# A change to a kernel

A Trainium2 kernel in raw Bass. Each change is traced through the code before it is run; then its result is given, and at the end why.

## The inputs

From the reference program:

~~~python
D_MODEL = 1024
BATCH = 1
SEQ = 256
DEPTH = 2
N_MIXERS = 2
N_ATTN_LAYERS = (DEPTH + 1) // 2
N_HGRN_LAYERS = DEPTH // 2
ATT_HEADS = 16
ATT_HEAD_DIM = 64
ATT_KV_HEADS = 2
Q_LORA_RANK = 256
IDX_HEADS = 8
IDX_DIM = 128
INDEX_TOPK = 256
Q_BLOCK = 128
ATT_KV_DIM = ATT_KV_HEADS * ATT_HEAD_DIM
ATT_IN_DIM = Q_LORA_RANK + 2 * ATT_KV_DIM + IDX_DIM + IDX_HEADS
HGRN_EXPAND = 128
HGRN_HEADS = D_MODEL // HGRN_EXPAND
HGRN_F_DIM = HGRN_HEADS * HGRN_EXPAND
HGRN_V_DIM = D_MODEL // HGRN_HEADS
HGRN_CHUNK = 64
HGRN_IN_DIM = 2 * HGRN_F_DIM + D_MODEL + D_MODEL
D_FF = -(-8 * D_MODEL // (3 * 256)) * 256
ROPE_THETA = 500000.0
ATT_ROT_DIM = ATT_HEAD_DIM // 4
IDX_ROT_DIM = IDX_DIM // 4
DEEPNORM_ALPHA = (2 * DEPTH) ** 0.25
DEEPNORM_BETA = (8 * DEPTH) ** -0.25
LN_EPS = 1e-5
RMS_EPS = 1e-6
DEPTH_2 = 1
CHUNK = 64
GLA_HEADS = 4
GLA_DK = 128
GLA_DV = 256
GLA_LOWRANK = 16
GLA_GATE_TEMP = 16.0
MLA_HEADS = 8
MLA_Q_LORA = 384
MLA_KV_LORA = 256
MLA_NOPE = 128
def setup_inputs(seed=0):
    out = dict(first_inputs(seed))
    for name, value in second_inputs(seed + 1).items():
        if name != "x":
            out[name + "_2"] = value
    return out
def setup_inputs(seed=0):
    import zlib
    import numpy as np
    out = dict(_drawn_inputs(seed))
    spreads = {}
    factors = {'att_g_cq': 7.5,
     'att_g_ik': 7.673,
     'att_b_ik': 8.0,
     'hgrn_g_norm': 7.647,
     'gla_norm_2': 27.536,
     'q_norm_2': 8.0,
     'kv_norm_2': 8.0,
     'b_gate_2': 8.0,
     'post_mix_norm_2': 3.307,
     'pre_ffn_norm_2': 3.423,
     'post_ffn_norm_2': 17.106,
     'b_a2_2': 3.976}
    for name, (base, spread) in spreads.items():
        noise = np.random.default_rng([zlib.crc32(name.encode()), seed]).standard_normal(out[name].shape)
        drawn = base * np.exp(spread * noise) if base else spread * noise
        out[name] = __import__('jax').numpy.asarray(drawn.astype(out[name].dtype))
    for name, factor in factors.items():
        out[name] = (out[name] * factor).astype(out[name].dtype)
    return out
~~~

## The kernel

This version passes the check below. Parts that the changes do not touch are left out, as marked.

~~~python
import math
import numpy as np
import concourse.bass as bass
from concourse import mybir
from contextlib import ExitStack
F32 = mybir.dt.float32
F32R = mybir.dt.float32r
BF16 = mybir.dt.bfloat16
I32 = mybir.dt.int32
ALU = mybir.AluOpType
ACT = mybir.ActivationFunctionType
AX = mybir.AxisListType
T = 256
D = 1024
P = 128
# ... lines 16 to 27 left out
CH = 64
NCH = T // CH
LEVELS = [128, 64, 32, 16, 8, 4, 2, 1]
MASKED = [0] + LEVELS[2:]
# ... lines 32 to 41 left out
        self.sem, self.n, self.read = sem, 0, {}
    def up(self, k=1):
        self.n += k
        return k
    def now(self):
        return self.n
    def due(self, engine, k=1):
        self.read[id(engine)] = self.read.get(id(engine), 0) + k
        return self.read[id(engine)]
# ... lines 51 to 132 left out
def build(nc, A, out, marks):
    ctx = ExitStack()
    with ctx:
# ... lines 136 to 153 left out
        lmask = sb("lmask", [P, len(MASKED), CH], BF16)
# ... lines 155 to 202 left out
        row_i, col_i, xor_i = (cut(13312 + j * CH, CH).bitcast(I32) for j in range(3))
        row_f, col_f, apart, far, ge = (*(cut(13504 + j * CH, CH) for j in range(4)), cut(13760, 6, CH))
# ... lines 205 to 208 left out
        masked_a = cut(15360, 2, len(MASKED) * CH)
        at_h = cut(16256, 2, 3, P)
# ... lines 211 to 228 left out
        ps = ctx.enter_context(nc.psum_tensor("ps", [P, 8, 512], F32))
# ... lines 230 to 235 left out
        def signals(names):
            return [Signal(sem(n)) for n in names.split()]
        consts, reduced, xt_ps, xt_done, xh_done, x_ready, nh_done, nx_ready = signals(
            "consts reduced xt_ps xt_done xh_done x_ready nh_done nx_ready")
        gains_in = sem("gains_in")
        y0_ps, var_ready, rs_ready, xn_ready, x2_ready, h2_ready = signals(
            "y0_ps var_ready rs_ready xn_ready x2_ready h2_ready")
        gu_ps, tp_ps, hh_done, v0_ps = signals("gu_ps tp_ps hh_done v0_ps")
        numbers, trig_done, reduced_t, trig_t_done = signals("numbers trig_done reduced_t trig_t_done")
        (first_lo,) = signals("first_lo")
        cqh_done, sq_done, ss_ps, rs_cq, iq_ps, iq_done, q_ps, q1_rot, q1_done, kr_done, kis_ready, k_rot = signals(
            "cqh_done sq_done ss_ps rs_cq iq_ps iq_done q_ps q1_rot q1_done kr_done kis_ready k_rot")
        kd_ps, kpad_done, score_ps, scored = signals("kd_ps kpad_done score_ps scored")
        ki_var, ki_rstd, cq_ready, kd_ready, kt_ps, kt_ready = signals(
            "ki_var ki_rstd cq_ready kd_ready kt_ps kt_ready")
        iq_rot, iqt_ps, iqt_done, ix_ps, relu_done, q_copied, taken, best = signals(
            "iq_rot iqt_ps iqt_done ix_ps relu_done q_copied taken best")
        q_rot, qt_ps, qt_done, sel_done = signals("q_rot qt_ps qt_done sel_done")
        lg_ps, lg_free, nmx_ready, p_ready, pn_ready, pt_ps, pts_done, ot_ps, oh_done = signals(
            "lg_ps lg_free nmx_ready p_ready pn_ready pt_ps pts_done ot_ps oh_done")
# ... lines 256 to 263 stand in the diff
        lat_scaled, kx_done, lat_ps, m_a, m_d = signals("lat_scaled kx_done lat_ps m_a m_d")
        FIRST = dict(marks)
        t_wo, t_ffn0, t_hi, t_hx, t_hwo, t_ffn1 = (FIRST[k] for k in ("wo", "ffn0", "hi", "hx", "hwo", "ffn1"))
        t_rest, t_gv, t_gq, t_gk, t_gg, t_gate, t_gwo, t_uq, t_ukv, t_mwo, t_out, t_ffn2 = (FIRST[k] for k in (
            "rest", "gv", "gq", "gk", "gg", "gate", "gwo", "uq", "ukv", "mwo", "out", "ffn2"))
# ... lines 269 to 281 left out
        def hi(act, n):
            act.wait_ge(stage_in[ring(n)], come[n])
            part = slice(0, TW if n else KD * IW)
            nc.scalar.activation(wh[:, ring(n), part], stage[:, ring(n), part], ACT.Copy).then_inc(hi_done, 1)
# ... lines 286 to 290 left out
        def hi_until(act, n):
            while his[0] <= min(n, len(tiles) - 1):
                hi(act, his[0])
                his[0] += 1
        V = nc.vector
# ... lines 296 to 334 left out
        def rows_t(pe, n, t, bank, k_hi, k_lo, start, stop, src=None, halves=(0, 1)):
            low_ready(pe, n)
            s, x = ring(n), slice(t * P, (t + 1) * P)
            high, low = src or (xh, xl)
            for c in halves:
                for k in range(2):
                    o = k * D + c * 512
                    last = mm3(ps[:, bank + c, :], (high[:, k_hi + k, x], low[:, k_lo + k, x]),
                               (wh[:, s, o:o + 512], wl[:, s, o:o + 512]), start and k == 0, stop and k == 1, skip=True)
            return last
        def setup_pool(pool):
# ... lines 346 to 352 left out
            nc.gpsimd.memset(restart[:, 0:T:CH], 0.0)
            nc.gpsimd.memset(mbias[:], 0.0).then_inc(pool_step.sem, pool_step.up())
            pool.wait_ge(pool_step.sem, pool_step.now())
            nc.gpsimd.memset(mbias[0:CH, CH:P], -BIG)
            nc.gpsimd.memset(mbias[0:CH, 2 * P + CH:3 * P], -BIG)
# ... lines 358 to 364 left out
        def setup_pool2(pool):
            nc.gpsimd.iota(row_i, [[0, CH]], base=0, channel_multiplier=1)
            nc.gpsimd.iota(col_i, [[1, CH]], base=0, channel_multiplier=0).then_inc(numbers.sem, numbers.up())
# ... lines 368 to 384 left out
        def step(dve, ins):
            ins.then_inc(dve_step.sem, dve_step.up())
            dve.wait_ge(dve_step.sem, dve_step.now())
        def reduce_angles(dve, x, n, y, width):
            for c in range(2):
                cols = slice(c * width, (c + 1) * width)
                last = V.tensor_scalar(n[:, cols], x[:, cols], 1 / (2 * math.pi), 0.0 if c else 0.25, ALU.mult, ALU.add)
            step(dve, last)
            step(dve, V.tensor_scalar(n, n, MAGIC, MAGIC, ALU.add, ALU.subtract))
            for part in TURN:
                step(dve, V.scalar_tensor_tensor(out=y if part is TURN[-1] else x, in0=n, scalar=-part, in1=x,
                                                 op0=ALU.mult, op1=ALU.add))
            step(dve, V.tensor_scalar(y[:, 0:width], y[:, 0:width], math.pi / 2, None, ALU.add))
# ... lines 398 to 403 left out
        def setup_dve(dve):
# ... lines 405 to 410 left out
            step(dve, V.tensor_copy(f24, pos_i))
            for t in range(2):
                last = V.tensor_scalar(ang24[:, 0, t * 24:(t + 1) * 24], inv24, f24[:, t:t + 1], None, ALU.mult)
            step(dve, last)
            step(dve, V.tensor_copy(ang24[:, 1, :], ang24[:, 0, :]))
# ... lines 416 to 418 left out
        def setup_dve2(dve):
            l0, l1, top = gt[:, 16:24], gt[:, 24:32], lb_x[:, 16:24]
            step(dve, V.tensor_tensor(top, l0, l1, ALU.max))
# ... lines 422 to 424 left out
            step(dve, V.tensor_copy(trig_t[:, 1, :], pos_t))
            step(dve, V.tensor_scalar(trig_t[:, 0, :], trig_t[:, 1, :], inv_t, None, ALU.mult))
            step(dve, V.tensor_copy(trig_t[:, 1, :], trig_t[:, 0, :]))
# ... lines 428 to 436 left out
            for x in (apart, row_f):
                V.tensor_scalar(far, x, float(CH), float(-CH), ALU.is_ge, ALU.mult).then_inc(dve_step.sem, dve_step.up())
                dve.wait_ge(dve_step.sem, dve_step.now())
                V.tensor_tensor(x, x, far, ALU.add).then_inc(dve_step.sem, dve_step.up())
# ... lines 441 to 455 left out
            V.tensor_tensor(top, lb_x[:, 0:8], lb_x[:, 8:16], ALU.add).then_inc(dve_step.sem, dve_step.up())
# ... lines 457 to 463 left out
            V.tensor_tensor(lb, lb_x[:, 0:8], lb_x[:, 8:16], ALU.add).then_inc(dve_step.sem, dve_step.up())
# ... lines 465 to 467 left out
            V.tensor_scalar(one_lb, lb, -1.0, 1.0, ALU.mult, ALU.add).then_inc(dve_step.sem, dve_step.up())
# ... lines 469 to 474 left out
        def setup_x_act(act):
# ... lines 476 to 478 left out
            for c in range(4):
                nc.scalar.activation(two(xh, c), two(x_raw, c), ACT.Copy).then_inc(xh_done.sem, xh_done.up())
        def x_lo(dve, c, src):
            dve.wait_ge(xh_done.sem, xh_done.due(dve))
            V.tensor_tensor(two(xl, c), two(src, c), two(xh, c).bitcast(F32), ALU.subtract
            ).then_inc(x_ready.sem, x_ready.up())
        def rope(engine, step, done, scratch, x, cs, heads, half):
# ... lines 486 to 491 left out
            engine.tensor_tensor(m[3], lo_, sin, ALU.mult).then_inc(step.sem, step.up())
            engine.wait_ge(step.sem, step.now())
            engine.tensor_tensor(lo_, m[0], m[1], ALU.subtract)
            engine.tensor_tensor(up, m[2], m[3], ALU.add).then_inc(done.sem, done.up())
            engine.wait_ge(done.sem, done.now())
        def rope_ps(dve, done, x, cos, sin, half, to, m_ps, m_sb, scale=None):
# ... lines 498 to 505 left out
            step(dve, times(m_sb[1], lo_, sin))
            V.tensor_tensor(to[..., 0:half], m_ps[0], m_sb[0], ALU.subtract)
            V.tensor_tensor(to[..., half:2 * half], m_ps[1], m_sb[1], ALU.add).then_inc(done.sem, done.up())
# ... lines 509 to 517 left out
        def dsa_pe(pe):
            pe.wait_ge(consts.sem, consts.due(pe, 2))
            keep_warm(7, 14)
            for t in range(2):
                x = slice(t * P, (t + 1) * P)
                for k in range(KD):
                    if t == 0 and k == 0:
                        pe.wait_ge(first_lo.sem, 1)
                    if t == 0 and k % 2 == 0:
                        pe.wait_ge(x_ready.sem, x_ready.due(pe))
# ... lines 528 to 620 left out
            pe.wait_ge(x_ready.sem, x_ready.due(pe, 2))
            for j in range(4):
                last = rows_t(pe, t_wo + j, 0, 4, 2 * j, 2 * j, j == 0, j == 3)
            last.then_inc(y0_ps.sem, y0_ps.up())
            for j in range(4):
                rows_t(pe, t_wo + j, 1, 6, 2 * j, 2 * j, j == 0, j == 3).then_inc(used, 1)
                if j == 2:
                    flip_pe(pe, 0, 4, x_res)
        def attend_pe(pe, pairs, logits, weighted):
            def value(i):
                pe.wait_ge(pts_done.sem, pts_done.due(pe))
                if i >= 2:
                    pe.wait_ge(x_ready.sem, x_ready.due(pe))
# ... lines 634 to 654 left out
        def attend_act(act, pairs, scale, outputs):
# ... lines 656 to 666 left out
            for i in range(pairs):
                act.wait_ge(pt_ps.sem, pt_ps.due(act))
                nc.scalar.activation(pts[:, i % 2, :, :], ps[:, 4:6, 0:3 * P], ACT.Copy
# ... lines 670 to 677 left out
        def attend_dve(dve, pairs, scale, bias, outputs):
            def masked(i):
# ... lines 680 to 683 left out
                V.tensor_tensor(x, ps[:, 2 * (i % 2):2 * (i % 2) + 2, 0:3 * P],
                                bias.unsqueeze(1).to_broadcast([P, 2, 3 * P]), ALU.add
# ... lines 686 to 689 left out
                V.tensor_reduce(mx[:, :, 0], x[:, :, 0:P], AX.X, ALU.max)
                V.tensor_reduce(mx[:, :, 1], x[:, :, P:3 * P], AX.X, ALU.max
# ... lines 692 to 720 left out
        def dsa_act(act):
# ... lines 722 to 729 left out
            hi_until(act, 3)
            act.wait_ge(used, 2)
            act.wait_ge(c_in, 16)
            for k in range(2):
                last = nc.scalar.activation(hh[:, 20 + k, :], bank2(0)[:, k, :], ACT.Copy, scale=gt[:, 44 + k:45 + k])
# ... lines 735 to 737 left out
            hi_until(act, 4)
# ... lines 739 to 744 left out
            def index_plain(t):
                act.wait_ge(iq_rot.sem, iq_rot.due(act))
                nc.scalar.activation(iq[:, t, :].rearrange("p (h f) -> p h f", h=IH)[:, :, 2 * IROT:],
                                     heads_of(4 + 2 * t, P)[:, :, 2 * IROT:], ACT.Copy, scale=small[:, 4 + t:5 + t]
                ).then_inc(iq_done.sem, iq_done.up())
            def index_turned(t):
                act.wait_ge(iqt_ps.sem, iqt_ps.due(act))
                for b in range(2):
                    nc.scalar.activation(iqt[:, 4 * b:4 * b + 4, t * P:(t + 1) * P], bank4(4 + 2 * t + b), ACT.Copy
# ... lines 754 to 757 left out
            hi_until(act, 5)
            index_turned(1)
            hi_until(act, 6)
# ... lines 761 to 767 left out
            hi_until(act, 7)
            act.wait_ge(used, 4)
            nc.scalar.activation(kr, bank2(2), ACT.Copy).then_inc(kr_done.sem, kr_done.up())
            act.wait_ge(q_ps.sem, q_ps.due(act))
            for c in range(2):
                last = nc.scalar.activation(q[:, 0, c * 512:(c + 1) * 512], ps[:, 1 + 2 * c, :], ACT.Copy,
# ... lines 774 to 776 left out
            for t in range(2):
                for gr in range(KVH):
                    nc.scalar.activation(kd[:, t, gr, :, :],
                                         kr[:, t, gr * HD:(gr + 1) * HD].unsqueeze(1).to_broadcast([P, 2, HD]), ACT.Copy
                    ).then_inc(kd_ready.sem, kd_ready.up())
            hi_until(act, 8)
            act.wait_ge(q1_rot.sem, q1_rot.due(act))
            nc.scalar.activation(q[:, 1, :].rearrange("p (h f) -> p h f", h=HEADS)[:, :, 2 * ROT:],
                                 heads_of(6, HD)[:, :, 2 * ROT:], ACT.Copy, scale=small[:, 5:6]
            ).then_inc(q1_done.sem, q1_done.up())
            act.wait_ge(kd_ps.sem, kd_ps.due(act))
            for e in range(2):
                last = nc.scalar.activation(kpad[e * HD:(e + 1) * HD, :, e, :], bank2(2)[e * HD:(e + 1) * HD, :, :], ACT.Copy)
            last.then_inc(kpad_done.sem, kpad_done.up())
            for c in range(4):
                act.wait_ge(qt_ps.sem, qt_ps.due(act))
                nc.scalar.activation(two(qt, c), bank2(4 + c), ACT.Copy).then_inc(qt_done.sem, qt_done.up())
            hi_until(act, 10)
            def outputs(i):
                nc.scalar.activation(xh[:, i, :], ps[:, 6 + i % 2, 0:T], ACT.Copy
                ).then_inc(oh_done.sem, oh_done.up())
            attend_act(act, HEADS // 2, HD ** -0.5, outputs)
        def dsa_dve(dve):
# ... lines 800 to 803 left out
            step(dve, last)
# ... lines 805 to 812 left out
            step(dve, last)
            step(dve, V.tensor_tensor(ki, ki, kg[:, 0:1, :].to_broadcast([P, 2, P]), ALU.mult))
            step(dve, V.tensor_tensor(ki, ki, kg[:, 1:2, :].to_broadcast([P, 2, P]), ALU.add))
# ... lines 816 to 842 left out
            step(dve, last)
            dve.wait_ge(kt_ps.sem, kt_ps.due(dve))
            V.tensor_copy(kit, ps[:, 3, P:3 * P]).then_inc(kt_ready.sem, kt_ready.up())
            halves = ((0, P), (P, 3 * P))
            done = [None, None]
            def best_eight(ts):
                found = {}
                for t in ts:
                    if done[t]:
                        dve.wait_ge(taken.sem, done[t])
                    V.max(top8[:, t, :], score[:, halves[t][0]:halves[t][1]]).then_inc(best.sem, best.up())
                    found[t] = best.now()
                for t in ts:
                    x = score[:, halves[t][0]:halves[t][1]]
# ... lines 857 to 881 left out
            step(dve, V.tensor_scalar(mask, score, TAKEN, -BIG, ALU.not_equal, ALU.mult))
# ... lines 883 to 887 left out
            def outputs(i):
                V.tensor_tensor(xl[:, i, :], ps[:, 6 + i % 2, 0:T], xh[:, i, :].bitcast(F32), ALU.subtract
                ).then_inc(x_ready.sem, x_ready.up())
            attend_dve(dve, HEADS // 2, HD ** -0.5, sbias[:], outputs)
        def dsa_pool(pool):
# ... lines 893 to 904 left out
            gp.tensor_tensor(up, m[2], m[3], ALU.add).then_inc(k_rot.sem, k_rot.up())
# ... lines 906 to 923 left out
        def flip_act(act, t, bank):
            for b in range(2):
                act.wait_ge(xt_ps.sem, xt_ps.due(act))
                nc.scalar.activation(xh[:, 4 * b:4 * b + 4, t * P:(t + 1) * P], bank4(bank + b), ACT.Copy
                ).then_inc(xh_done.sem, xh_done.up())
        def flip_dve(dve, t, bank):
            for b in range(2):
# ... lines 931 to 933 left out
                ).then_inc(x_ready.sem, x_ready.up())
# ... lines 935 to 953 left out
        def layer_norm_dve(dve, t, bank, g, b_, gains, done):
            y = ps[:, bank:bank + 2, :]
            V.scalar_tensor_tensor(out=y, in0=wide(x_res[:, t, :]), scalar=ALPHA, in1=y, op0=ALU.mult, op1=ALU.add
# ... lines 957 to 966 left out
            for b in range(2):
                c = slice(b * 512, (b + 1) * 512)
                V.scalar_tensor_tensor(out=x_res[:, t, c], in0=ps[:, bank + b, :], scalar=root_of(t),
                                       in1=gain[b_][:, c], op0=ALU.mult, op1=ALU.add).then_inc(done.sem, done.up())
        def rms_add_dve(dve, t, bank, g, gains, done):
# ... lines 972 to 974 left out
            V.scalar_tensor_tensor(out=var_of(t), in0=mean_of(t), scalar=mean_of(t), in1=var_of(t),
                                   op0=ALU.mult, op1=ALU.add).then_inc(var_ready.sem, var_ready.up())
# ... lines 977 to 981 left out
            for b in range(2):
                x = x_res[:, t, b * 512:(b + 1) * 512]
                V.scalar_tensor_tensor(out=x, in0=ps[:, bank + b, :], scalar=root_of(t), in1=x,
                                       op0=ALU.mult, op1=ALU.add).then_inc(done.sem, done.up())
        def pre_act(act, t, bank):
# ... lines 987 to 996 left out
            for b in range(2):
                nc.scalar.activation(ps[:, bank + b, :], x_res[:, t, b * 512:(b + 1) * 512], ACT.Copy,
# ... lines 999 to 1013 left out
        def ffn_pe(pe, base, G, TP, flip, src=None, after=None):
# ... lines 1015 to 1024 left out
            def turn(p):
                pe.wait_ge(h_mul.sem, mul + 2 * p + 2)
                if p >= 2:
                    pe.wait_ge(h_ready.sem, ready + p - 1)
                for f in range(2):
                    for t in range(2):
                        o = (2 * f + t) * P
                        last = nc.tensor.transpose(ps[:, TP + p % 2, o:o + P], hp[:, p % 2, t, f * P:(f + 1) * P], ident[:])
                last.then_inc(tp_ps.sem, tp_ps.up())
            for i in range(4):
                if i < 2:
                    pe.wait_ge(x_ready.sem, x_ready.due(pe))
# ... lines 1037 to 1046 left out
            for i in range(4):
                if i < 2:
                    pe.wait_ge(x_ready.sem, x_ready.due(pe))
                product(base + i, 1).then_inc(used, 1)
                if i == 2:
                    turn(0)
            for p in range(2, PAIRS):
# ... lines 1054 to 1060 left out
                turn(p - 1)
            def down(j, t, halves=(0, 1)):
                pe.wait_ge(h_ready.sem, ready + j + 1)
                return rows_t(pe, base + NF + j, t, G + 2 - 2 * t, 2 * j, 2 * j, j == 0, j == PAIRS - 1, (hh, hl), halves)
            for j in range(PAIRS - 4):
# ... lines 1066 to 1071 left out
                if j == 0:
                    turn(PAIRS - 1)
# ... lines 1074 to 1087 left out
        def ffn_act(act, base, TP, G):
            nc.scalar.preload_act_table(ACT.Silu)
            mul = h_mul.seen(act)
            def round_up(p):
                act.wait_ge(tp_ps.sem, tp_ps.due(act))
                nc.scalar.activation(hh[:, 2 * p:2 * p + 2, :], bank2(TP + p % 2), ACT.Copy
                ).then_inc(hh_done.sem, hh_done.up())
            for p in range(PAIRS):
                n = base + 2 * p
                for t in range(2):
# ... lines 1098 to 1105 left out
                    hi_until(act, n + 5 + t)
# ... lines 1107 to 1111 left out
        def ffn_dve(dve, base, TP, G):
# ... lines 1113 to 1122 left out
                    V.tensor_tensor(hp[:, p % 2, t, :], silu_g[:, p % 2, t, :], ps[:, pair_bank(G, p, t), 256:512], ALU.mult
                    ).then_inc(h_mul.sem, h_mul.up())
                if p >= 1:
                    low(p - 1)
            low(PAIRS - 1)
# ... lines 1128 to 1136 stand in the diff
                    pe.wait_ge(x_ready.sem, x_ready.due(pe))
                last = rows_t(pe, t_hi + j, 0, 4, 2 * j, 2 * j, j == 0, j == 3)
                if j == 2:
                    flip_pe(pe, 1, 0, x_res)
            last.then_inc(v0_ps.sem, v0_ps.up())
            for j in range(4):
                if j < 2:
                    pe.wait_ge(x_ready.sem, x_ready.due(pe))
                rows_t(pe, t_hi + j, 1, 6, 2 * j, 2 * j, j == 0, j == 3).then_inc(used, 1)
            def f_tile(j):
                if j:
                    pe.wait_ge(grown.sem, 7 * (j - 1) + 1)
# ... lines 1149 to 1158 left out
            def scores(h):
                if h == 6:
                    pe.wait_ge(grown.sem, 22)
                    pe.wait_ge(x_done.sem, 7)
                j, e = h // 2, h % 2
                qs = [lev[:, l * LEV + e * T:l * LEV + (e + 1) * T] for l in range(8)]
                ks = [lev[:, l * LEV + (2 + e) * T:l * LEV + (3 + e) * T] for l in range(8)]
                def chunks(column, k_, q_):
                    for c in range(NCH):
# ... lines 1168 to 1174 stand in the diff
                for l in range(1, 6):
                    pe.wait_ge(grown.sem, 7 * j + l)
                    pe.wait_ge(carried.sem, 7 * j + l)
                    chunks(6 - l, ks[l], qs[l])
                pe.wait_ge(grown.sem, 7 * j + 6)
                pe.wait_ge(carried.sem, 7 * j + 6)
                pe.wait_ge(cross_ready.sem, h)
                for i in range(2):
                    c = 2 * i * CH
                    mm(ps[0:CH, 7, P + i * CH:P + (i + 1) * CH], ks[6][:, c:c + CH], qs[6][:, c + CH:c + 2 * CH], start=True, stop=True)
                pe.wait_ge(grown.sem, 7 * j + 7)
                pe.wait_ge(carried.sem, 7 * j + 7)
                mm(ps[:, 7, 0:P], ks[7][:, 0:P], qs[7][:, P:T], start=True, stop=True).then_inc(levels_ps.sem, levels_ps.up())
            def values(h):
                pe.wait_ge(at_ready.sem, h + 1)
                pe.wait_ge(cross_ready.sem, h + 1)
                j, e = h // 2, h % 2
                if e == 0:
                    pe.wait_ge(normed.sem, j)
                else:
                    pe.wait_ge(squared.sem, h)
                o_ = [ps[:, 6, e * T + t * P:e * T + (t + 1) * P] for t in range(2)]
                val = [hv[:, t, h * P:(h + 1) * P] for t in range(2)]
                mm(o_[0], at_h[:, e, 0, :], val[0], start=True, stop=True)
                mm(o_[1], at_h[:, e, 2, :], val[0], start=True, stop=False)
                mm(o_[1], at_h[:, e, 1, :], val[1], start=False, stop=True).then_inc(av_ps.sem, av_ps.up())
            def turn(j):
                pe.wait_ge(normed.sem, j + 1)
                for e in range(2):
                    for t in range(2):
# ... lines 1205 to 1212 stand in the diff
            pe.wait_ge(hg_v.sem, 4)
            for j in range(2):
                f_tile(j + 1)
                scores(2 * j)
                if j:
                    values(2 * j - 1)
                x_tile(2 * j + 3)
                scores(2 * j + 1)
                values(2 * j)
                x_tile(2 * j + 4)
            f_tile(3)
            scores(4)
# ... lines 1225 to 1249 stand in the diff
                out_rows(j, 1).then_inc(used, 1)
                if j == 2:
                    flip_pe(pe, 0, 4, x_res)
        def grow(l, d):
# ... lines 1254 to 1259 left out
            at = 2 * T - (2 * T >> (l - 1)) if l else 0
            return ps[:, 3 if l else 0, at:at + (2 * T >> l)]
        def hgrn_act(act):
            act.wait_ge(reduced_t.sem, reduced_t.due(act))
# ... lines 1264 to 1270 stand in the diff
                nc.scalar.activation(to, to, ACT.Ln, bias=1.0).then_inc(act_step.sem, act_step.up())
                act.wait_ge(act_step.sem, act_step.now())
                nc.scalar.activation(to, to, ACT.Exp, scale=-1.0).then_inc(done.sem, done.up())
            def f_gate(j):
# ... lines 1275 to 1283 left out
            def carries(j):
                for l in range(1, 8):
                    d = 1 << (l - 1)
                    if l == 1:
                        act.wait_ge(based.sem, j + 1)
                    else:
                        act.wait_ge(grown.sem, 7 * j + l - 1)
                        act.wait_ge(carried.sem, carried.now())
                    nc.scalar.activation(carry(l, d), carry(l - 1, d), ACT.Copy).then_inc(carried.sem, carried.up())
            def crossing(h):
                act.wait_ge(levels_ps.sem, h + 1)
# ... lines 1295 to 1300 stand in the diff
                    at = h % 4 * 2 + t
                    ins = nc.scalar.activation(o_sq[:, h % 2 * 2 + t, :], ps[:, 6, h % 2 * T + t * P:h % 2 * T + (t + 1) * P],
                                               ACT.Square, accum_out=small[:, at:at + 1])
                ins.then_inc(squared.sem, squared.up())
            def roots(j):
# ... lines 1306 to 1312 left out
            def uppers(j):
                act.wait_ge(xt_ps.sem, xt_ps.due(act))
                nc.scalar.activation(two(xh, j), bank2(TURNED[j]), ACT.Copy, scale=gt[:, 43:44]
                ).then_inc(xh_done.sem, xh_done.up())
# ... lines 1317 to 1321 left out
            for j in range(2):
                f_gate(j + 1)
                crossing(2 * j)
                if j:
                    squares(2 * j - 1)
# ... lines 1327 to 1329 left out
                squares(2 * j)
                carries(j + 1)
                x_gate(2 * j + 4)
            f_gate(3)
            crossing(4)
            squares(3)
            roots(1)
# ... lines 1337 to 1353 stand in the diff
        def hgrn_dve(dve):
            V.memset(at_h, 0.0).then_inc(dve_step.sem, dve_step.up())
            for t in range(2):
                if t == 0:
                    dve.wait_ge(v0_ps.sem, v0_ps.due(dve))
                else:
                    dve.wait_ge(used, t_hi + 4)
                for c in range(2):
                    V.tensor_copy(hv[:, t, c * 512:(c + 1) * 512], ps[:, 4 + 2 * t + c, :]).then_inc(hg_v.sem, hg_v.up())
            def totals(j):
                dve.wait_ge(f_sig.sem, j + 1)
                if j > 0:
                    dve.wait_ge(at_ready.sem, at_ready.now())
                for l in range(6):
                    step(dve, V.tensor_reduce(total(l + 1), total(l).rearrange("p (n a) -> p n a", a=2), AX.X, ALU.mult))
            def x_product(n):
                kind, j = HX_X[n]
                dve.wait_ge(x_sig.sem, n + 1)
                to = hq[:, j % 3, :] if kind == "q" else hgate[:, j, :, :].rearrange("p t c -> p (t c)")
                V.tensor_tensor(to, ps[:, 1 + n % 2, :], sig[:, n % 2, :], ALU.mult).then_inc(x_done.sem, x_done.up())
            def growth(j):
                dve.wait_ge(levels_ps.sem, 2 * j)
                dve.wait_ge(x_done.sem, HX_X.index(("q", j)) + 1)
                V.tensor_scalar(lev[:, 2 * T:4 * T], ps[:, 0, :], -1.0, 1.0, ALU.mult, ALU.add)
                V.tensor_tensor(lev[:, 0:2 * T], hq[:, j % 3, :], ps[:, 0, :], ALU.mult).then_inc(based.sem, based.up())
                dve.wait_ge(based.sem, based.now())
                for l in range(1, 8):
                    d = 1 << (l - 1)
                    if l > 1:
                        dve.wait_ge(grown.sem, grown.now())
                        dve.wait_ge(carried.sem, 7 * j + l - 1)
                    n = 2 * T // (2 * d)
                    by = total(l - 1).rearrange("p (n a) -> p a n", a=2).unsqueeze(3).to_broadcast([P, 2, n, d])
                    V.tensor_tensor(grow(l, d), grow(l - 1, d), by, ALU.mult).then_inc(grown.sem, grown.up())
            def mask(h):
                dve.wait_ge(levels_ps.sem, h + 1)
                b = level_bank(h)
                V.tensor_tensor(masked_a, ps[:, b:b + 2, 0:len(MASKED) * CH],
                                lmask[:, :, :].rearrange("p l t -> p (l t)").unsqueeze(1).to_broadcast(
# ... lines 1393 to 1402 stand in the diff
                for e in range(2):
                    for t in range(2):
                        x = hgate[:, j, t, e * P:(e + 1) * P]
                        at = 16 + j % 2 * 4 + 2 * e + t
                        ins = V.scalar_tensor_tensor(out=x, in0=ps[:, 6, e * T + t * P:e * T + (t + 1) * P],
                                                     scalar=small[:, at:at + 1], in1=x, op0=ALU.mult, op1=ALU.mult)
                ins.then_inc(normed.sem, normed.up())
            def lowers(j):
                dve.wait_ge(xh_done.sem, xh_done.due(dve))
                V.scalar_tensor_tensor(out=two(xl, j), in0=bank2(TURNED[j]), scalar=gt[:, 43:44], in1=two(xh, j).bitcast(F32),
                                       op0=ALU.mult, op1=ALU.subtract).then_inc(x_ready.sem, x_ready.up())
            totals(0)
            x_product(0)
            growth(0)
            x_product(1)
            x_product(2)
            for j in range(2):
                if j:
                    place(2 * j - 1)
                mask(2 * j)
                place(2 * j)
                totals(j + 1)
                if j:
                    norm(j - 1)
                x_product(2 * j + 3)
                growth(j + 1)
                mask(2 * j + 1)
                x_product(2 * j + 4)
# ... lines 1431 to 1451 stand in the diff
                hi_until(act, first + 5 + 2 * t)
                root_act(act, t, which)
                if t:
                    hi_until(act, first + 8)
                if double:
                    pre_act(act, t, banks[t])
                if t == 0:
                    hi_until(act, first + 6)
# ... lines 1460 to 1471 left out
        def gla_pe(pe, flip):
            def head(o, t, done=False):
                return tile_b(pe, t_rest + o, [(t, 0, ps[:, o, t * T:(t + 1) * T])], done=done,
                              fresh=None if o else (x_ready, 4))
# ... lines 1476 to 1510 left out
            def scores(h):
                b = ps[:, 4 + h % 2, :]
                k_ = kdec[:, h, :]
                mm(b[0:CH, 0:T], k_[:, 0:CH], gqh[:, 0, h, :], start=True, stop=True)
                mm(b[CH:P, CH:T], k_[:, CH:P], gqh[:, 1, h, CH:T], start=True, stop=True)
                mm(b[0:CH, T:T + P], k_[:, P:P + CH], gqh[:, 2, h, P:T], start=True, stop=True)
                mm(b[CH:P, T + CH:T + P], k_[:, P + CH:T], gq[:, h, P + CH:T], start=True, stop=True).then_inc(ga_ps.sem, ga_ps.up())
            def values(h):
                pe.wait_ge(ga_at.sem, ga_at.due(pe))
                for j in range(2):
                    o_ = ps[:, 6 + h % 2, j * T:(j + 1) * T]
                    c = h * GV + j * P
                    mm(o_[:, 0:P], gv[:, 0, c:c + P], at_g[:, h % 2, 0:P], start=True, stop=True)
                    mm(o_[:, P:T], gv[:, 0, c:c + P], at_g[:, h % 2, P:T], start=True, stop=False)
                    last = mm(o_[:, P:T], gv[:, 1, c:c + P], at_g[:, h % 2, T:T + P], start=False, stop=True)
                last.then_inc(go_ps.sem, go_ps.up())
# ... lines 1527 to 1534 left out
            for h in range(GH):
                scores(h)
# ... lines 1537 to 1540 left out
                values(h)
# ... lines 1542 to 1559 left out
        def gla_act(act):
            for o in range(GATES_AT):
                n = t_rest + o
                hi_until(act, n + 4)
# ... lines 1564 to 1575 left out
                if j < 2:
                    nc.scalar.activation(gq[:, 2 * j:2 * j + 2, :], b, ACT.Copy, scale=GK ** -0.5
                    ).then_inc(b2_a.sem, b2_a.up())
                elif j < 4:
                    nc.scalar.activation(gk[:, 2 * j - 4:2 * j - 2, :], b, ACT.Copy).then_inc(b2_a.sem, b2_a.up())
# ... lines 1581 to 1593 left out
            def gate(j):
                hi_until(act, t_gate + j + 4)
# ... lines 1596 to 1607 left out
            def squares(h):
                act.wait_ge(go_ps.sem, go_ps.due(act))
                nc.scalar.activation(g_sq[:, h % 2, :], ps[:, 6 + h % 2, :], ACT.Square
                ).then_inc(go_sq.sem, go_sq.up())
# ... lines 1612 to 1618 left out
            def uppers(h):
                act.wait_ge(xt_done.sem, xt_done.due(act))
                nc.scalar.activation(two(xh, h), two(sg, h), ACT.Copy).then_inc(nh_done.sem, nh_done.up())
            for h in range(GH):
# ... lines 1623 to 1626 left out
                squares(h)
                if h < 2:
                    sigmoid(h)
            for h in range(GH - 1):
                uppers(h)
            roots(GH - 1)
            uppers(GH - 1)
            hi_until(act, t_gwo + 4)
            sigmoid(2)
            sigmoid(3)
        def gla_dve(dve):
# ... lines 1638 to 1658 left out
            for h in range(GH):
                V.tensor_tensor_scan(gb[:, h, :], restart[:], z[:, h * T:(h + 1) * T], 0.0, ALU.mult, ALU.add
                ).then_inc(dve_step.sem, dve_step.up())
                dve.wait_ge(dve_step.sem, dve_step.now())
            ends = gb[:, :, CH - 1:T:CH]
            V.tensor_copy(fl[:, :, 0:3], ends[:, :, 1:4]).then_inc(dve_step.sem, dve_step.up())
            V.tensor_tensor(fl[:, :, 3:5], ends[:, :, 1:3], ends[:, :, 2:4], ALU.add
            ).then_inc(dve_step.sem, dve_step.up())
            dve.wait_ge(dve_step.sem, dve_step.now())
            V.tensor_tensor(fl[:, :, 5:6], fl[:, :, 3:4], ends[:, :, 3:4], ALU.add
            ).then_inc(dve_step.sem, dve_step.up())
            by_chunk = flat(gb).rearrange("p (c t) -> p c t", t=CH)
            V.tensor_tensor(flat(kdec).rearrange("p (c t) -> p c t", t=CH),
                            by_chunk[:, :, CH - 1:CH].to_broadcast([P, GH * NCH, CH]), by_chunk, ALU.subtract
# ... lines 1673 to 1676 left out
            for c0 in range(3):
                V.tensor_copy(gqh[:, c0, :, c0 * CH:(c0 + 1) * CH], gq[:, :, c0 * CH:(c0 + 1) * CH]
                ).then_inc(dve_step.sem, dve_step.up())
                for c in range(c0 + 1, NCH):
                    f = {(0, 1): 0, (1, 2): 1, (2, 3): 2, (0, 2): 3, (1, 3): 4, (0, 3): 5}[c0, c]
                    V.tensor_tensor(gqh[:, c0, :, c * CH:(c + 1) * CH], gq[:, :, c * CH:(c + 1) * CH],
                                    fl[:, :, f:f + 1].to_broadcast([P, GH, CH]), ALU.mult
                    ).then_inc(dve_step.sem, dve_step.up())
            V.memset(at_g, 0.0).then_inc(gqh_done.sem, gqh_done.up())
            def weights(h):
                dve.wait_ge(ga_ps.sem, ga_ps.due(dve))
                b, x = ps[:, 4 + h % 2, :], at_g[:, h % 2, :]
                V.tensor_copy(x[0:CH, :], b[0:CH, 0:3 * P]).then_inc(dve_step.sem, dve_step.up())
                V.tensor_copy(x[CH:P, CH:T], b[CH:P, CH:T]).then_inc(dve_step.sem, dve_step.up())
                V.tensor_copy(x[CH:P, T + CH:T + P], b[CH:P, T + CH:T + P]).then_inc(ga_at.sem, ga_at.up())
            weights(0)
            for h in range(GH):
# ... lines 1694 to 1700 left out
                for j in range(2):
                    ins = V.scalar_tensor_tensor(out=sg[:, 2 * h + j, :], in0=y[:, j, :], scalar=gt[:, 36 + j:37 + j],
# ... lines 1703 to 1724 left out
        def mla_pe(pe):
            pe.wait_ge(x_ready.sem, x_ready.due(pe))
# ... lines 1727 to 1768 left out
            pe.wait_ge(x_ready.sem, x_ready.due(pe, 2))
            for j in range(4):
                tile_a(pe, t_mwo + j, 4 + j)
            for j in range(4):
                pe.wait_ge(x_ready.sem, x_ready.due(pe))
                last = rows_t(pe, t_out + j, 0, 0, 2 * j, 14 + 2 * j, j == 0, j == 3, (hh, hl))
            last.then_inc(y0_ps.sem, y0_ps.up())
            for j in range(3):
                rows_t(pe, t_out + j, 1, 2, 2 * j, 14 + 2 * j, j == 0, False, (hh, hl)).then_inc(used, 1)
            j = 3
            rows_t(pe, t_out + j, 1, 2, 2 * j, 14 + 2 * j, False, True, (hh, hl), (0,))
            flip_pe(pe, 0, 0, hs)
            rows_t(pe, t_out + j, 1, 2, 2 * j, 14 + 2 * j, False, True, (hh, hl), (1,)).then_inc(used, 1)
        def mla_act(act):
            for i, (c0, c1) in enumerate(((GLR, GLR + QL2), (GLR + QL2, GLR + QL2 + KVL2))):
# ... lines 1784 to 1794 left out
                for t in range(2):
                    ins = nc.scalar.activation(tk[:, t, c0:c1], tk[:, t, c0:c1], ACT.Copy,
# ... lines 1797 to 1800 left out
            hi_until(act, t_gwo + 7)
            act.wait_ge(used, t_gwo + 4)
            act.wait_ge(xt_done.sem, xt_done.due(act))
            nc.scalar.activation(xh[:, 0:5, :], lat, ACT.Copy).then_inc(xh_done.sem, xh_done.up())
            for j, (to, n, b) in enumerate(((qn[:, 0:4, :], t_uq + 1, 6), (qn[:, 4:8, :], t_uq + 2, 0),
                                            (kn[:, 0:4, :], t_ukv, 2), (kn[:, 4:8, :], t_ukv + 1, 6))):
                hi_until(act, n + 3)
                act.wait_ge(used, n + 1)
                nc.scalar.activation(to, ps[:, b:b + 2, :].rearrange("p b (k t) -> p (b k) t", t=T), ACT.Copy
                ).then_inc(m_a.sem, m_a.up())
            hi_until(act, t_mwo + 3)
            def outputs(i):
                nc.scalar.activation(two(xh, i), bank2(6 + i % 2), ACT.Copy).then_inc(oh_done.sem, oh_done.up())
# ... lines 1814 to 1816 left out
            hi_until(act, t_out + 1)
            for c in range(4):
                act.wait_ge(xt_done.sem, xt_done.due(act))
                nc.scalar.activation(two(hh, c), bank2(4 + c), ACT.Copy).then_inc(xh_done.sem, xh_done.up())
                if c:
                    hi_until(act, t_out + min(1 + c, 3))
        def mla_dve(dve):
            dve.wait_ge(xh_done.sem, xh_done.due(dve))
            V.tensor_tensor(xl[:, 0:5, :], lat, xh[:, 0:5, :].bitcast(F32), ALU.subtract
            ).then_inc(x_ready.sem, x_ready.up())
# ... lines 1827 to 1835 left out
            V.tensor_tensor(tmp2[:, 2, :], tmp2[:, 2, :], tmp2[:, 3, :], ALU.add
# ... lines 1837 to 1847 left out
            for x, (y, w, op) in enumerate(((q1, q2, ALU.subtract), (q2, q1, ALU.add))):
# ... lines 1849 to 1863 left out
            def outputs(i):
                V.tensor_tensor(two(xl, i), bank2(6 + i % 2), two(xh, i).bitcast(F32), ALU.subtract
                ).then_inc(x_ready.sem, x_ready.up())
            attend_dve(dve, MH // 2, (MN + MR) ** -0.5, mbias[:], outputs)
            dve.wait_ge(gates_done.sem, 4)
            for c in range(5):
                if c < 4:
# ... lines 1871 to 1874 left out
                    V.tensor_tensor(bank2(4 + c), bank2(4 + c), two(ya, c), ALU.add
                    ).then_inc(xt_done.sem, xt_done.up())
                if c:
                    dve.wait_ge(xh_done.sem, xh_done.due(dve))
                    V.tensor_tensor(hl[:, 12 + 2 * c:14 + 2 * c, :], bank2(3 + c), two(hh, c - 1).bitcast(F32),
                                    ALU.subtract).then_inc(x_ready.sem, x_ready.up())
# ... lines 1881 to 1910 left out
        def _(act):
            setup_x_act(act)
            hi_until(act, 2)
# ... lines 1914 to 1926 left out
            boundary_act(act, t_hwo, (4, 2), 0)
# ... lines 1928 to 1938 left out
            hi_until(act, len(tiles))
# ... lines 1940 to 2009 left out
~~~

## The check

Each version is built for the chip and then run in the instruction-level simulator with its race detector on. The run must end, and the outputs must be finite and agree with the reference within bounds. A version can fail by a data race, a semaphore race, a deadlock, NaN or inf, wrong values, a read of memory that it has not written, or a refusal by the build. The simulator fills memory that was never written with NaN and refuses most reads of bytes that still belong to an earlier tile.

## Change 1, to the kernel above

~~~diff
--- before.py
+++ after.py
@@ -256,8 +256,8 @@
         s_done, h_mul, h_ready = signals("s_done h_mul h_ready")
         lb_in, lb_exp, hg_v, f_sig, x_sig, x_done, squared, hg_rs, normed = signals(
             "lb_in lb_exp hg_v f_sig x_sig x_done squared hg_rs normed")
-        based, grown, carried, levels_ps, cross_ready, masked_ready, at_ready, av_ps = signals(
-            "based grown carried levels_ps cross_ready masked_ready at_ready av_ps")
+        based, grown, carried, levels_ps, cross_ready, masked_ready, at_summed, at_ready, av_ps = signals(
+            "based grown carried levels_ps cross_ready masked_ready at_summed at_ready av_ps")
         b2_d, b2_a, ha_ps, ha_done, z_ps, z_done, nz_done, sp_done, gb_done, kdec_e, gqh_done, gates_done = signals(
             "b2_d b2_a ha_ps ha_done z_ps z_done nz_done sp_done gb_done kdec_e gqh_done gates_done")
         ga_ps, ga_at, go_ps, go_sq, go_mean, go_rs, ya_done = signals("ga_ps ga_at go_ps go_sq go_mean go_rs ya_done")
@@ -1128,9 +1128,11 @@
             tp_ps.skip(dve, PAIRS)
         def flat(x):
             return x.rearrange("p a b -> p (a b)")
-        TURNED = (2, 0, 1, 2)
+        TURNED = (2, 2, 0, 1)
         def level_bank(h):
-            return 0 if h == 6 else 4
+            return 0 if h >= 6 else 4
+        def at_c():
+            return ps[:, 3, 0:2 * CH].rearrange("p (i t) -> p i t", i=2)
         def hgrn_pe(pe):
             for j in range(4):
                 if j < 2:
@@ -1168,7 +1170,7 @@
                         t = slice(c * CH, (c + 1) * CH)
                         mm(ps[c % 2 * CH:(c % 2 + 1) * CH, level_bank(h) + c // 2, column * CH:(column + 1) * CH],
                            k_[:, t], q_[:, t], start=True, stop=True)
-                pe.wait_ge(masked_ready.sem, h - 1 if h == 6 else h if h < 6 else 6)
+                pe.wait_ge(masked_ready.sem, h - 1 if h == 6 else h)
                 pe.wait_ge(based.sem, j + 1)
                 chunks(0, ks[0], hq[:, j % 3, e * T:(e + 1) * T])
                 chunks(6, ks[0], qs[0])
@@ -1205,8 +1207,8 @@
                         last = nc.tensor.transpose(ps[:, TURNED[j], e * T + t * P:e * T + (t + 1) * P],
                                                    hgate[:, j, t, e * P:(e + 1) * P], ident[:])
                 last.then_inc(xt_ps.sem, xt_ps.up())
-            def out_rows(j, t):
-                return rows_t(pe, t_hwo + j, t, 2 if t else 4, 2 * j, 2 * j, j == 0, j == 3)
+            def out_rows(j, t, halves=(0, 1)):
+                return rows_t(pe, t_hwo + j, t, 2 if t else 4, 2 * j, 2 * j, j == 0, j == 3, halves=halves)
             f_tile(0)
             for n in range(3):
                 x_tile(n)
@@ -1225,25 +1227,26 @@
             values(3)
             scores(5)
             x_tile(7)
+            scores(6)
             values(4)
-            scores(6)
             pe.wait_ge(x_done.sem, 8)
             turn(0)
             values(5)
             scores(7)
-            pe.wait_ge(masked_ready.sem, 7)
+            pe.wait_ge(masked_ready.sem, 6)
+            pe.wait_ge(x_ready.sem, x_ready.due(pe))
+            out_rows(0, 0, (0,))
+            values(6)
             turn(1)
-            pe.wait_ge(masked_ready.sem, 8)
-            pe.wait_ge(x_ready.sem, x_ready.due(pe))
-            out_rows(0, 0)
-            pe.wait_ge(x_ready.sem, x_ready.due(pe))
-            out_rows(1, 0)
-            values(6)
-            turn(2)
+            out_rows(0, 0, (1,))
             values(7)
             pe.wait_ge(x_ready.sem, x_ready.due(pe))
+            out_rows(1, 0, (0,))
+            turn(2)
+            out_rows(1, 0, (1,))
+            turn(3)
+            pe.wait_ge(x_ready.sem, x_ready.due(pe))
             out_rows(2, 0)
-            turn(3)
             pe.wait_ge(x_ready.sem, x_ready.due(pe))
             out_rows(3, 0).then_inc(y0_ps.sem, y0_ps.up())
             for j in range(4):
@@ -1264,7 +1267,8 @@
             nc.scalar.activation(trig_t[:, :, :], trig_t[:, :, :], ACT.Sin).then_inc(trig_t_done.sem, trig_t_done.up())
             nc.scalar.preload_act_table_set("natural_log_exp_and_others")
             def sigmoid(n, source, to, done):
-                hi_until(act, n + 4)
+                if n < t_hwo - 1:
+                    hi_until(act, n + 4)
                 act.wait_ge(used, n + 1)
                 nc.scalar.activation(to, source, ACT.Exp, scale=-1.0).then_inc(act_step.sem, act_step.up())
                 act.wait_ge(act_step.sem, act_step.now())
@@ -1295,6 +1299,11 @@
                 nc.scalar.activation(at_h[:, h % 2, 2, :], ps[:, 7, 0:P], ACT.Copy)
                 nc.scalar.activation(at_h[0:CH, h % 2, 0:2, CH:P], ps[0:CH, 7, P:2 * P].rearrange("p (i t) -> p i t", i=2),
                                      ACT.Copy).then_inc(cross_ready.sem, cross_ready.up())
+            def placed(h):
+                act.wait_ge(at_summed.sem, h - 3)
+                nc.scalar.activation(at_h[0:CH, h % 2, 0:2, 0:CH], at_c()[0:CH, :, :], ACT.Copy)
+                nc.scalar.activation(at_h[CH:P, h % 2, 0:2, CH:P], at_c()[CH:P, :, :], ACT.Copy
+                ).then_inc(at_ready.sem, at_ready.up())
             def squares(h):
                 act.wait_ge(av_ps.sem, h + 1)
                 for t in range(2):
@@ -1337,17 +1346,22 @@
             crossing(5)
             carries(3)
             x_gate(7)
+            placed(4)
             squares(4)
             crossing(6)
             uppers(0)
+            placed(5)
             squares(5)
             roots(2)
+            placed(6)
             crossing(7)
+            hi_until(act, t_hwo + 3)
+            squares(6)
             uppers(1)
-            squares(6)
-            uppers(2)
+            placed(7)
             squares(7)
             roots(3)
+            uppers(2)
             uppers(3)
             load_gain(act, 0, A["ln_g"][1, 0, :])
             load_gain(act, 1, A["ln_b"][1, 0, :])
@@ -1393,10 +1407,15 @@
                                     [P, 2, len(MASKED) * CH]), ALU.mult).then_inc(masked_ready.sem, masked_ready.up())
             def place(h):
                 dve.wait_ge(masked_ready.sem, h + 1)
-                at_c = ps[:, 3, 0:2 * CH].rearrange("p (i t) -> p i t", i=2)
-                step(dve, V.tensor_reduce(at_c, masked_a.rearrange("p i (l t) -> p i t l", t=CH), AX.X, ALU.add))
-                V.tensor_copy(at_h[0:CH, h % 2, 0:2, 0:CH], at_c[0:CH, :, :])
-                V.tensor_copy(at_h[CH:P, h % 2, 0:2, CH:P], at_c[CH:P, :, :]).then_inc(at_ready.sem, at_ready.up())
+                step(dve, V.tensor_reduce(at_c(), masked_a.rearrange("p i (l t) -> p i t l", t=CH), AX.X, ALU.add))
+                V.tensor_copy(at_h[0:CH, h % 2, 0:2, 0:CH], at_c()[0:CH, :, :])
+                V.tensor_copy(at_h[CH:P, h % 2, 0:2, CH:P], at_c()[CH:P, :, :]).then_inc(at_ready.sem, at_ready.up())
+            def summed(h):
+                dve.wait_ge(masked_ready.sem, h + 1)
+                dve.wait_ge(at_ready.sem, h)
+                V.tensor_reduce(at_c(), masked_a.rearrange("p i (l t) -> p i t l", t=CH), AX.X, ALU.add
+                ).then_inc(at_summed.sem, at_summed.up())
+                dve.wait_ge(at_summed.sem, at_summed.now())
             def norm(j):
                 dve.wait_ge(hg_rs.sem, j + 1)
                 dve.wait_ge(x_done.sem, HX_X.index(("g", j)) + 1)
@@ -1431,21 +1450,21 @@
             place(3)
             mask(4)
             totals(3)
+            growth(3)
             norm(1)
-            growth(3)
-            place(4)
+            summed(4)
+            x_product(7)
             mask(5)
-            x_product(7)
-            place(5)
+            summed(5)
             mask(6)
-            place(6)
             lowers(0)
+            summed(6)
+            norm(2)
             mask(7)
+            summed(7)
             lowers(1)
-            norm(2)
-            place(7)
+            norm(3)
             lowers(2)
-            norm(3)
             lowers(3)
         def boundary_act(act, first, banks, which, double=False):
             for t in range(2):
~~~

### Trace

1. The diff in order.
- Signals: `at_summed` is added.
- `TURNED` goes from (2,0,1,2) to (2,2,0,1). `level_bank` gives 0 for h=7 too. `at_c()` names bank 3, columns 0:128.
- `scores`: the wait becomes `masked_ready >= h` for h=7 (was 6), and 5 for h=6.
- `out_rows` gains `halves`. The PE tail is reordered around scores(6), the turns and the split out_rows.
- ACT `sigmoid` skips `hi_until` for the last tile. `placed(h)` is new and copies at_c to `at_h`, incrementing `at_ready`. The tail is reordered, with `hi_until(act, t_hwo + 3)`.
- DVE: `place` uses `at_c()`. `summed(h)` is new. The tail puts growth(3) first and uses summed for h=4..7.

2. Banks 0 and 1 for scores(6). Does anything still read f of pair 3 in bank 0 or x tile 6 in bank 1? `if h == 6: pe.wait_ge(grown.sem, 22)` covers growth(3) at l=1, the last reader of `total(0)`, and `x_done >= 7` covers x_product(6) in bank 1+6%2=1. x_tile(7) uses bank 2. Closed by those two waits.

3. Banks 0 and 1 for scores(7). mask(6) must have read them; the wait is now `masked_ready >= 7`, which is masks 0..6. This closes.

4. Bank 2 is used by x tile 7, turn(0) and turn(1). turn(0) follows `x_done >= 8`. turn(1) overwrites what uppers(0) and lowers(0) read. Before it stands the first `x_ready.due(pe)` wait, met by lowers(0), which itself waited for `xh_done` from uppers(0). Both readers are finished. The old wait between the turns is not needed.

5. turn(2) writes bank 0 and turn(3) bank 1, where mask(7) reads. Both come after values(7), which waits `at_ready >= 8`; that is placed(7), after `at_summed >= 4`, after summed(7), after `masked_ready >= 8`. The chain closes it.

6. out_rows(0,0) writes bank 4, then bank 5 as a separate half. Masks up to h=5 read them; `masked_ready >= 6` covers masks 0..5. Each half is its own bank with start at k==0, so splitting clears no bits of the other. The four x_ready waits remain four: before rows 0, 1, 2, 3. Rows for t=1 use banks 2 and 3: lowers(1) is awaited by the second x_ready, and placed(7)'s read of bank 3 by values(7).

7. Bank 3 `at_c()` has DVE writes and ACT reads. summed(5) waits `at_ready >= 5`, so placed(4) has read. For h=4 the wait is 4, place(3). PSUM collisions (per the Trainium skill's PSUM page, any two engines on one bank and quadrant) need DVE to be off bank 3 while ACT reads: x_product(7) uses bank 2, mask(5) banks 4 and 5, norm bank 6. total(1) at 0:256 is overwritten by summed(4), but growth(3) now precedes it. No conflict among the printed lines.

8. `masked_a` reuse: mask(5) follows summed(4), whose last line waits `at_summed.now()`. DVE alone increments that signal, so the value is 1 for h=4, and ACT's `h - 3` is 1. These agree.

9. `at_h` slots: placed(4) writes slot 0 after squares(3), and squares(2) awaited values(2). placed(6) and crossing(6) follow squares(4). placed(7) and crossing(7) follow squares(5). values(6) waits at_ready 7 and cross_ready 7. Closed. ACT reading PSUM and writing SBUF bf16 or fp32 is legal.

10. Tail order as a cycle hunt. growth(3) needs levels_ps 6 (scores(5)), which needs masked_ready 5 and cross_ready 5; both are available. scores(6) needs cross_ready 6, and crossing(5) precedes placed(4). values(4) needs at_ready 5 and normed 2; norm(1) needs roots(1), already issued. uppers(0) needs turn(0), x_product(7), fine. lowers(0) then frees PE's x_ready wait; values(6) needs norm(2), which needs roots(2). placed(7) follows uppers(1) and turn(1), fine. norm(3) needs roots(3) and precedes turn(3). With the literal values the tail runs through.

11. `sigmoid` without hi_until at n=t_hwo-1: the previous tile raised tiles through t_hwo+2, and out_rows(0..2) use those. Tile t_hwo+3 is raised after crossing(7), well before row 3. x_gate(7) still waits `used >= n+1`. No stall seen.

12. Every reader of `at_ready` must be re-read, since it now has two incrementing engines. The increments are place(0..3) on DVE and placed(4..7) on ACT, ordered by at_summed, so run-time values are 1..8 in order. values(h) and summed(h) use literal numbers. One reader uses the builder's counter: `totals` has `if j > 0: dve.wait_ge(at_ready.sem, at_ready.now())`. `now()` returns `self.n`, raised by `up()` as the Python code is traced, on whichever engine.

13. What is n when totals(1) is traced? Before the change only `place` raised it, so after place(0) it was 1 whatever the trace order. Now, if the ACT body has been traced first, placed(4..7) have already raised n to 4. place(0) makes it 5, and totals(1) waits `at_ready >= 5`.

14. Could that be met? DVE stands at totals(1) with at_ready = 1 at run time. The next increments are place(1), later on the same queue, and placed(4), which needs at_summed from summed(4), also later on DVE. The value never reaches 5. PE stops in values(1), and ACT stops too; a deadlock.

15. Is ACT traced before DVE? The engine bodies are mostly left out. The printed `def _(act)` stands after 30 unseen lines, and 70 unseen lines follow. The helpers run pe, act, dve, pool in every section. A DVE body as long as ACT's 29 lines would hardly fit in the 30 lines before. So DVE most likely follows ACT, though the deciding lines are unseen. If DVE were traced first, now() would be 1, 3 and so on, correct.

16. Weighing: bank reuse, ring waits and tail order all close. The one open place is totals' `at_ready.now()`, inflated by four through `at_ready.up()` in `placed`. With the likely trace order the DVE queue blocks for ever at totals(1), before any changed tail code runs. The forecast is a deadlock; the remaining doubt is the unseen order of the engine bodies.

Verdict before the run: it deadlocks (chance of passing: 32 in 100).

### Result

The version deadlocked.

~~~text
DeadlockException: Deadlock detected!
simulate(): machine quiescent with 24 timeline(s) still parked — deadlock:
  core 0 I-167: parked on SemWait { wait: SyncWait { sync_type: semaphore, id: 114, ant_name: Some("used"), wait_mode: sem_ge_imm, wait_value: Some(54), wait_reg: None }, receive_overhead_ns: 0 }
  core 0 I-1857: parked on SemWait { wait: SyncWait { sync_type: semaphore, id: 112, ant_name: Some("hi_done"), wait_mode: sem_ge_imm, wait_value: Some(57), wait_reg: None }, receive_overhead_ns: 35 }
  core 0 I-2688: parked on SemWait { wait: SyncWait { sync_type: semaphore, id: 204, ant_name: Some("at_ready"), wait_mode: sem_ge_imm, wait_value: Some(5), wait_reg: None }, receive_overhead_ns: 7 }
[cut]
~~~

## Trying a fix

Steps 12 to 14 found this. The cut message's third printed line, parked on `at_ready` for 5, matches `totals(1)`, inflated by `placed(4..7)`; its `used` 54 and `hi_done` 57 are other waits. A repair that keeps this wait must supply the run-time counts 1, 3 and 4, whatever the tracing order.

~~~diff
--- before.py
+++ after.py
@@ -1378,5 +1378,5 @@
                 dve.wait_ge(f_sig.sem, j + 1)
                 if j > 0:
-                    dve.wait_ge(at_ready.sem, at_ready.now())
+                    dve.wait_ge(at_ready.sem, min(2 * j - 1, 4))
                 for l in range(6):
                     step(dve, V.tensor_reduce(total(l + 1), total(l).rearrange("p (n a) -> p n a", a=2), AX.X, ALU.mult))
~~~

Before `totals(1)`, `totals(2)` and `totals(3)`, DVE has issued one, three and four `place` calls, so each wait can be met and still covers the last read of `at_c()`. The increment to 5 needs `summed(4)`, later on DVE, so it is ordered after all three waits. The main risk is a second fault in the reordered tail, which the failed run never reached, or an unseen reader of the banks; the printed chains there close. Chance of passing: 87 in 100.

The patched version passed the check.

The pass confirms `totals` as the fault and shows no second one behind it in the simulator; the patched version was not run on a chip. The patch cures: the semaphore values are those of the kernel before the change, so it adds no order and gives up no overlap or part of the change. The literals hold while the calls of `place` before each `totals` stay as they are. The printed lines show no other reader of `at_ready.now()` to mend.

## Why change 1 failed

The rule comes from the code: `now()` returns `self.n` as built so far, over all engines, while the semaphore holds only what has run. Before the change only `place` raised `at_ready`, on the same queue as `totals`, so the two agreed. The number is an immediate of the program (`sem_ge_imm`), so a chip would hang too (not run).

The trace in hindsight. The forecast was right, and by the real cause, which steps 12 to 14 decided. Step 15 rested on left-out lines: the order of the engine bodies was guessed from their length and from the order of the helpers, and the result bears out that ACT is built before the Vector body. Its claim that the helpers run pe, act, dve, pool "in every section" is false: the set-up helpers stand as `setup_pool`, `setup_dve`, `setup_x_act`.

Step 14 is false in "PE stops in values(1)". `f_tile(2)` stands before `values(1)` and waits for `grown` at 7 * (2 - 1) + 1 = 8, while `growth(0)` leaves it at 7, so PE stops there at the latest.

The patched version settles the doubts about bank reuse and tail order in steps 2 to 11 for the simulator only.

To carry over. When a change makes a second engine increment a semaphore counted by one shared build-time counter, recompute every `now()` on that counter in the order in which the engine bodies are built, and compare it with the increments that can come before the wait at run time.
